# A change to a kernel

A Trainium2 kernel in raw Bass. Each change is traced through the code before it is run; then its result is given, and at the end why.

## The inputs

From the reference program:

~~~python
D_MODEL = 1024
BATCH = 1
SEQ = 256
DEPTH = 1
D_MIX = D_MODEL
D_A = D_MIX // 2
D_B = D_MIX - D_A
HEAD_CH = 64
N_HEADS_A = D_A // HEAD_CH
N_HEADS_B = D_B // HEAD_CH
CONV_A_WIDTH = 3
CONV_B_WIDTH = 31
D_IN = 3 * D_A + 2 * D_B
N_GROUPS = 4
EXPERTS_PER_GROUP = 8
N_EXPERTS = N_GROUPS * EXPERTS_PER_GROUP
TOP_K_IN_GROUP = 2
D_EXPERT = D_MODEL // 2
EPS = 1e-6
DEPTH_2 = 2
CHUNK = 64
HEAD_DIM = 64
H_A = 8
LEFT_CHUNKS = 8
REL_MAX = 256
H_B = 4
H_C = 8
H_IDX = 4
D_IDX = 64
TOPK_MAX = 256
H_X = 4
MEM_LEN = 256
D_FF = -(-8 * D_MODEL // (3 * 256)) * 256
QB = 128
ROPE_THETA = 10000.0
W_A = H_A * HEAD_DIM
W_B = H_B * 2 * HEAD_DIM
W_C = H_C * HEAD_DIM
IN_SPLITS = (W_A, W_A, W_A, W_B, W_B, W_B, W_C, W_C, W_C, H_IDX * D_IDX, D_IDX, H_IDX, 3 * D_MODEL)
N_IN = 3 * W_A + 3 * W_B + 3 * W_C + H_IDX * D_IDX + D_IDX + H_IDX + 3 * D_MODEL
REL_TABLE = CHUNK + REL_MAX
_drawn_inputs = setup_inputs
def setup_inputs(seed=0):
    out = dict(first_inputs(seed))
    for name, value in second_inputs(seed + 1).items():
        if name != "x":
            out[name + "_2"] = value
    return out
def setup_inputs(seed=0):
    import zlib
    import numpy as np
    out = dict(_drawn_inputs(seed))
    spreads = {}
    factors = {'b_route_group': 8.0, 'b_route_expert': 3.048, 'norm_cross_2': 6.014, 'mem_norm_2': 4.153}
    for name, (base, spread) in spreads.items():
        noise = np.random.default_rng([zlib.crc32(name.encode()), seed]).standard_normal(out[name].shape)
        drawn = base * np.exp(spread * noise) if base else spread * noise
        out[name] = __import__('jax').numpy.asarray(drawn.astype(out[name].dtype))
    for name, factor in factors.items():
        out[name] = (out[name] * factor).astype(out[name].dtype)
    return out
~~~

## The kernel

This version passes the check below. Parts that the changes do not touch are left out, as marked.

~~~python
from contextlib import ExitStack
import numpy as np
import concourse.bass as bass
from concourse import mybir
F32 = mybir.dt.float32
F32R = mybir.dt.float32r
I32 = mybir.dt.int32
ALU = mybir.AluOpType
ACT = mybir.ActivationFunctionType
AX = mybir.AxisListType
P = 128
SEQ = 256
D = 1024
KD = D // P
# ... lines 15 to 22 left out
N_EXPERTS = N_GROUPS * PER_GROUP
PAIRS = N_EXPERTS // 2
D_EXPERT = 512
SLOTS = 64
MAX_PASSES = SEQ // SLOTS
# ... lines 28 to 38 left out
RAW = 3
PARTS = 4
LAST_ROWS = 3
PIECE = 4096
# ... lines 43 to 142 left out
def with_splits(work):
# ... lines 144 to 147 left out
    for w in work:
# ... lines 149 to 180 left out
        held = w[0] in ("gates", "probs", "scores", "turn", "apply", "cross_q", "square_b", "sums", "evac", "rope", "index_product", "subln_sums") or (w[0] == "exp" and w[1] >= 24)
# ... lines 182 to 213 left out
        elif kind in ("proj", "proj_v"):
# ... lines 215 to 251 left out
        at[name] = (d, before[d])
        before[d] += 1
def build(nc, x, mem, cst, vec1, vec2, relpad, w_in, w_out, w1, w3, w2, w_in_2, w_up_a, w_up_b, w_up_c,
# ... lines 255 to 264 left out
    with ExitStack() as ctx:
        def sb(name, shape, dt=F32):
            return ctx.enter_context(nc.sbuf_tensor(name, shape, dt))
        def sem(name):
            return ctx.enter_context(nc.semaphore(name))
        def view(t, at, *dims):
            n = int(np.prod(dims))
            ap = t[:, at:at + n]
            if len(dims) == 2:
                return ap.rearrange("p (a b) -> p a b", a=dims[0])
            if len(dims) == 3:
                return ap.rearrange("p (a b c) -> p a b c", a=dims[0], b=dims[1])
            return ap
# ... lines 278 to 286 stand in the diff
        hs = sb("hs", [P, 2 * KD * SEQ])
        consts = sb("consts", [P, N_CONST])
        memT = sb("memT", [P, KD, SEQ])
        std = sb("std", [P, SEQ])
        rstd = sb("rstd", [P, SEQ])
        eps = sb("eps", [P, 1])
        v1 = sb("v1", [P, N_VEC1])
        v2 = sb("v2", [P, N_VEC2])
# ... lines 295 to 297 left out
        with ExitStack() as experts:
            moe_parts = experts.enter_context(nc.sbuf_tensor("moe_parts", [P, 2 * TT * D + TT * 4 * SLOTS + 2 * SEQ + 2 * D], F32R))
        big = sb("big", [P, 24 * SEQ])
        qk = sb("qk", [P, 16 * SEQ])
# ... lines 302 to 312 left out
        rtok = sb("rtok", [P, 16])
# ... lines 314 to 335 left out
        spare = [wp[:, 0:PIECE], hs[:]]
# ... lines 337 to 348 left out
        ysb_at = 0
        ysb_hi, ysb_lo = view(moe_parts, 0, D), view(moe_parts, D, D)
        htok_hi, htok_lo = view(moe_parts, 2 * D, TT, D), view(moe_parts, (2 + TT) * D, TT, D)
# ... lines 352 to 357 stand in the diff
        hid = view(qk, D, D_EXPERT)
        hidT = view(qk, D + D_EXPERT, 4, P)
        xs = outs[:, 0:2].rearrange("p a k n -> p (a k) n")
        gates = view(big, 0, 24, SEQ)
        heads = {n: view(qk, 4 * SEQ * i, 4, SEQ) for i, n in enumerate(("qa", "ka", "qb", "kb"))}
# ... lines 363 to 373 left out
        def small(*dims):
            n = int(np.prod(dims))
            at = used[0]
# ... lines 377 to 393 left out
        rank = small(TT, N_EXPERTS)
        count, most, more = small(2, 1), small(1), small(2, MAX_PASSES)
# ... lines 396 to 401 stand in the diff
        (ident_in, up_half, consts_in, mem_in, squares_a, x_in, vec1_in, vec2_in, turned, sq_ready, sums_done, std_ready,
         dve_chain, pad_ready, conv_a_ready, yb_part, centred, silu_b, y_part, xg_half, x_squares, x_summed, half_done, gate_half,
          sig_half, ua_copied, mem_squares, mem_ready, mix_sums, mix_root, c_squares, b_squares, factor_ready, heads_turned, bank_out,
# ... lines 405 to 411 stand in the diff
         h_hi_ready, h_lo_ready, gates_ready, held, conv_ready, shifted, kx_ready, mixed_ready, silu_ready,
         layer_chain, last_chain, otok_ready, out_done, xg_ready, sums8_ready, tok_ready, xo_bank, gate_ready,
         x_bank, dn_bank, both_ready, squares_x,
         act_ready, gate_scaled, keys_done, last_squares,
         last_sums, last_turned, tok_out_ready) = (sem(n) for n in (
            "ident_in up_half consts_in mem_in squares_a x_in vec1_in vec2_in turned sq_ready sums_done std_ready "
            "dve_chain pad_ready conv_a_ready yb_part centred silu_b y_part xg_half x_squares x_summed half_done gate_half "
            "sig_half ua_copied mem_squares mem_ready mix_sums mix_root c_squares b_squares factor_ready heads_turned bank_out "
# ... lines 420 to 426 stand in the diff
            "h_hi_ready h_lo_ready gates_ready held conv_ready shifted kx_ready mixed_ready silu_ready "
            "layer_chain last_chain otok_ready out_done xg_ready sums8_ready tok_ready xo_bank gate_ready "
            "x_bank dn_bank both_ready squares_x "
            "act_ready gate_scaled keys_done last_squares last_sums last_turned tok_out_ready").split())
        def duo(name):
            return psum[:, seats[name][0], :]
# ... lines 433 to 454 left out
        def rotate(eng, r, l):
# ... lines 456 to 459 left out
            for at in range(0, P, 32):
                eng.dma_start(turned_sines[at:at + 32], sines[at ^ 32:(at ^ 32) + 32]
                              ).then_inc(rot_odd if r % 2 else rot_even, 16)
        def rotation_in(eng, r, l):
            if r % 2:
                eng.wait_ge(rot_odd, (l * 2 + r // 2 + 1) * 64)
# ... lines 466 to 472 stand in the diff
            eng.wait_ge(raw_full[i % RAW], (l * a_layer + so_far) * 16)
        def product_done(eng, i, l):
            if is_split(LAYER_PIECES[i]):
                eng.wait_ge(chunk_used, l * N_CHUNKS + SPLIT_THROUGH[i] + PARTS)
            else:
                eng.wait_ge(direct_done, l * N_DIRECT + DIRECT_THROUGH[i])
        def parts_ready(eng, n, l, before=0):
# ... lines 480 to 483 left out
        def low_part(eng, n, l):
            eng.wait_ge(w_hi_ready, l * N_CHUNKS + n + 1)
            if eng is nc.gpsimd:
                eng.sem_inc(held, 1)
# ... lines 488 to 523 left out
        w1_v, w3_v, w2_v = moe_ap(w1), moe_ap(w3), moe_ap(w2)
# ... lines 525 to 537 left out
        def _(sp):
# ... lines 539 to 565 left out
            def load_w2(q):
                load(q, w2_v, 4, ring_at[2], full_at[2])
            def following(first):
                with sp.Fori(0, PAIRS // 2 - 1) as i:
                    for odd in (1, 0):
                        n = first + i * 2 + (2 - odd)
                        sp.wait_ge(w1_done, n + 1)
                        load_w1(i * 2 + (3 - odd), 1 - odd)
                        sp.wait_ge(w3_done, n + 1)
                        load_w3(i * 2 + (2 - odd))
                        sp.wait_ge(w2_done, n + 1)
                        load_w2(i * 2 + (2 - odd))
# ... lines 578 to 584 stand in the diff
            load_w3(0)
            sp.wait_ge(bank_out, 4)
            load_w2(0)
# ... lines 588 to 595 left out
            n_pass = sp.value_load(passes[0:1, 0:1], min_val=1, max_val=MAX_PASSES)
            n_more = sp.value_load(passes[0:1, 1:2], min_val=0, max_val=MAX_PASSES - 1)
            with sp.If(n_more):
                with sp.Fori(1, n_pass) as p:
                    first = p * PAIRS
                    sp.wait_ge(w1_done, first)
                    load_w1(0, 0)
                    sp.wait_ge(w3_done, first + 1)
                    load_w3(0)
                    sp.wait_ge(w2_done, first + 1)
                    load_w2(0)
                    sp.wait_ge(w1_done, first + 1)
                    load_w1(1, 1)
# ... lines 609 to 616 stand in the diff
                        if l == 0:
                            sp.wait_ge(both_ready, 1)
                        else:
                            sp.wait_ge(h_lo_ready, l * N_FRESH)
                            sp.dma_start(v2[:], vec2[l:l + 1].rearrange("a p n -> (a p) n")).then_inc(vec2_in, 16)
# ... lines 622 to 627 stand in the diff
                        return w[bass.ds(l, 1)].rearrange("a (k p) n -> (a p) k n", p=P)
                    if kind == "in":
                        _, at, n = piece
                        dst, src = view(slot, 0, KD, n), rows(w_in_2, KD)[:, :, at:at + n]
                    elif kind == "up":
                        w = (w_up_a, w_up_b, w_up_c)[piece[1]]
                        dst, src = view(slot, 0, 4, D), rows(w, 4)
                    elif kind == "out":
                        a = piece[1] * HALF
                        dst, src = view(slot, 0, KD, HALF), rows(w_out_2, KD)[:, :, a:a + HALF]
# ... lines 638 to 643 left out
                    elif kind == "gu":
# ... lines 645 to 647 left out
                        sp.dma_start(dst[:, :, 0, :], src[:, :, 0, :]).then_inc(raw_full[j % RAW], 16)
# ... lines 649 to 652 left out
                    sp.dma_start(dst, src).then_inc(raw_full[j % RAW], 16)
# ... lines 654 to 664 left out
        def _(pe):
# ... lines 666 to 692 left out
            def head_sums(name, first):
                enter(pe, name)
                for t in range(TT):
                    for k in range(4):
                        at = (t * 4 + k) * 2
# ... lines 698 to 700 left out
            def head_factors(name, half):
                pe.wait_ge(factor_ready, half + 1)
                enter(pe, name)
                for t in range(TT):
                    for k in range(4):
                        at = (t * 4 + k) * 2
# ... lines 707 to 751 left out
            def layer_sums(which, l):
                at = {"mix": 0, "cross": 1, "ffn": 2}[which]
# ... lines 754 to 794 left out
            def first_project(i, name, l):
# ... lines 796 to 825 left out
                products(3, slice(0, KD), [w_hi], h_lo, KD - 1).then_inc(chunk_used, 1)
# ... lines 827 to 900 left out
            last.then_inc(ranks_done, 1)
            pe.wait_ge(passes_ready, 1)
# ... lines 903 to 908 stand in the diff
                for half, d in enumerate((0, 3)):
                    pe.wait_ge(scat_added, n * 2 + half + 1)
                    g = view(psum[:, d, :], 0, 4, SEQ)
# ... lines 912 to 918 left out
            def turn_weights(pair, duos):
                pe.wait_ge(sel_ready, duos + 1)
# ... lines 921 to 923 left out
                pe.wait_ge(share_ready, duos + 1)
                for e in range(2):
                    rows, expert = slice(e * SLOTS, (e + 1) * SLOTS), pair * 2 + e
                    for t in range(TT):
                        last = mm(psum[rows, 1, SEQ:SEQ + 2], chosen[:, t, expert * SLOTS:(expert + 1) * SLOTS],
                                  share[:, t, expert, :], start=(t == 0), stop=(t == TT - 1),
                                  skip_group_check=True)
                last.then_inc(selT_done, 1)
            def scatter(n, at, half):
                d = (0, 3)[half]
                pe.wait_ge(ysb_ready, n * 2 + half + 1)
                pe.wait_ge(scat_added, n * 2 + half + 1)
                for k in range(4):
                    kk = half * 4 + k
                    for part in (ysb_hi, ysb_lo):
# ... lines 939 to 965 stand in the diff
                    last = pe.transpose(psum[:, 2, f * P:(f + 1) * P], hid[:, f * P:(f + 1) * P], ident)
                last.then_inc(hidT_done, 1)
                scatter(n, 1 - pair, 1)
                if pair == 0:
                    turn_weights(1, duos)
                elif more_follow:
# ... lines 972 to 998 stand in the diff
                    for t in range(TT):
                        last = mm(duo("dn_0")[:, 2 * t:2 * t + 2], sq[:, k, t * P:(t + 1) * P], c("mean_model")[:, 0:2],
                                  start=(k == 0 and t == 0), stop=(k == KD - 1), skip_group_check=True)
# ... lines 1002 to 1009 left out
            def last_banks(l):
                for j in range(4):
                    for o in (2 * j, 2 * j + 1):
                        to = view(duo(f"dn_{o // 4}"), 0, 4, SEQ)[:, o % 4, :]
                        for k in range(KF - LAST_ROWS, KF):
# ... lines 1015 to 1018 left out
                            last = mm(to, lo[:, o, :], act_hi[:, k, :], start=False, stop=(k == KF - 1),
                                      skip_group_check=True)
# ... lines 1021 to 1027 left out
            for l in range(LAYERS):
                for w in WORK:
# ... lines 1030 to 1034 left out
                    elif kind == "proj_v":
                        i, name = w[1], f"p_{w[2]}"
                        enter(pe, name, l)
                        for o in range(4):
# ... lines 1039 to 1041 left out
                            for t in range(TT):
                                to = duo(name)[:, t * 512:(t + 1) * 512]
                                for j in range(2):
# ... lines 1045 to 1048 left out
                                    last = mm(to, h_lo[:, k, tok], hi[:, j, :], start=False, stop=(k == KD - 1),
                                              skip_group_check=True)
                            last.then_inc(chunk_used, 1)
# ... lines 1052 to 1061 left out
                    elif kind == "index_product":
# ... lines 1063 to 1067 left out
                        for h in range(4):
                            cc, r = h // 2, h % 2
                            rows = slice(64 * r, 64 * r + 64)
# ... lines 1071 to 1081 left out
                    elif kind == "scores":
# ... lines 1083 to 1094 left out
                        for r in range(2):
                            rows = slice(64 * r, 64 * r + 64)
# ... lines 1097 to 1099 left out
                    elif kind == "turn":
# ... lines 1101 to 1103 left out
                        at = 0
# ... lines 1105 to 1110 left out
                    elif kind == "apply":
# ... lines 1112 to 1122 left out
                        else:
                            v = vx if ukind == "X" else vals[:, 0]
                            for r in range(2):
                                for kt in range(nt):
                                    at = r * nt + kt
# ... lines 1128 to 1204 left out
                    elif kind == "down":
# ... lines 1206 to 1218 left out
                        for o in range(KD):
                            to = view(duo(f"dn_{o // 4}"), 0, 4, SEQ)[:, o % 4, :]
                            mm(to, hi[:, o, :], act_hi[:, k, :], start=(k == 0 and o % 2 == 0), stop=False,
                               skip_group_check=True)
                            mm(to, hi[:, o, :], act_lo[:, k, :], start=False, stop=False, skip_group_check=True)
                            last = mm(to, lo[:, o, :], act_hi[:, k, :], start=False, stop=(k == KF - 1),
                                      skip_group_check=True)
# ... lines 1226 to 1229 left out
                        else:
                            pe.wait_ge(dn_bank, l * 4 + 4)
                            pe.sem_inc(chunk_used, 1)
        @block.scalar
        def _(act_e):
            nca = nc.scalar
            def f(out_ap, in_ap, func, **kw):
                return nca.activation(out_ap, in_ap, func, **kw)
            def copy(out_ap, in_ap):
                return nca.activation(out_ap, in_ap, ACT.Copy)
            for d in range(DUOS):
                act_e.sem_inc(duo_free[d], 1)
            for half in range(2):
                act_e.wait_ge(xg_half, half + 1)
                copy(xT[:, half * 4:half * 4 + 4, :], view(duo(f"x{half}"), 0, 4, SEQ)).then_inc(free_of(f"x{half}"), 1)
# ... lines 1245 to 1255 left out
            copy(ua[:, :, PAD_A:PAD_A + SEQ], view(duo("win2"), 0, 4, SEQ)).then_inc(free_of("win2"), 1)
            for half in range(2):
                act_e.wait_ge(turned, half + 3)
                copy(mem_raw[:, half * 4:half * 4 + 4, :], view(duo(f"mem{half}"), 0, 4, SEQ)).then_inc(free_of(f"mem{half}"), 1)
# ... lines 1260 to 1273 left out
            for k in range(4):
                act_e.wait_ge(yb_part, k + 1)
                f(yT[:, 4 + k, :], cb[:, k, :], ACT.Silu, bias=g1("ln_b")[:, k:k + 1]).then_inc(silu_b, 1)
# ... lines 1277 to 1302 left out
            n_pass = act_e.value_load(passes[0:1, 0:1], min_val=1, max_val=MAX_PASSES)
            def gathered_tokens(duos):
                for half, d in enumerate((0, 3)):
                    act_e.wait_ge(gathered, duos * 2 + half + 1)
                    copy(xs[:, half * 4:half * 4 + 4, :], view(psum[:, d, :], 0, 4, SEQ)).then_inc(xs_ready, 1)
            def combination(n, pair):
# ... lines 1309 to 1327 stand in the diff
                with act_e.Fori(0, PAIRS // 2 - 1) as q:
                    for pair in range(2):
                        turn(p * PAIRS + q * 2 + pair, p * (PAIRS // 2) + q, pair, True)
                for pair in range(2):
                    turn(p * PAIRS + (PAIRS - 2 + pair), p * (PAIRS // 2) + (PAIRS // 2 - 1), pair, False)
            for l in range(LAYERS):
                for w in WORK_SPLIT:
                    kind = w[0]
                    if kind == "split":
                        n = w[1]
# ... lines 1338 to 1340 left out
                        act_e.wait_ge(chunk_used, l * N_CHUNKS + PARTS + buffer_user(n) + 1)
                        copy(chunk_part(w_hi, n), chunk_raw(n)).then_inc(w_hi_ready, 1)
                    elif kind == "norm":
                        which = w[1]
# ... lines 1345 to 1350 stand in the diff
                        elif which == "cross":
                            product_done(act_e, 20, l)
                        for k in range(KD):
                            if k % 2 == 0:
                                act_e.wait_ge(x_bank, l * 12 + BANKS[which] + k // 2 + 1)
                            f(h_hi[:, k, :], xT[:, k, :], ACT.Copy, scale=gain[:, k:k + 1]).then_inc(h_hi_ready, 1)
                    elif w == ("square", "mix") and l == 0:
                        for k in range(KD):
                            last = f(sq[:, k, :], xT[:, k, :], ACT.Square, scale=g1("norm_final")[:, k:k + 1])
# ... lines 1360 to 1366 left out
                    elif kind == "root":
                        act_e.wait_ge(sums_done, l * 4 + (1 if w[1] == "mix" else 4))
# ... lines 1369 to 1378 left out
                    elif kind == "proj_v":
# ... lines 1380 to 1382 left out
                        for t in range(TT):
                            last = f(values[name][:, t, :], duo(f"p_{name}")[:, t * HALF:(t + 1) * HALF], ACT.Copy,
                                     scale=tok_mix[:, t:t + 1])
                        last.then_inc(free_of(f"p_{name}"), 1)
                    elif kind == "index_proj":
# ... lines 1388 to 1390 left out
                        copy(score[64:128, :], duo("p_idx")[64:128, 512:768]).then_inc(idx_raw, 1)
                    elif kind == "gates":
                        if w[3] == 3:
# ... lines 1394 to 1396 left out
                            f(part, part, ACT.Tanh, scale=0.5).then_inc(gates_ready, 1)
# ... lines 1398 to 1405 left out
                    elif kind == "turn":
# ... lines 1407 to 1410 left out
                        copy(probsT[:, u % 2, 0:n], duo(f"u_{u}")[:, 0:n]).then_inc(probsT_ready, 1)
# ... lines 1412 to 1462 left out
        def _(v):
# ... lines 1464 to 1492 left out
            def gate_inputs(half):
# ... lines 1494 to 1500 left out
                if half:
                    v.sem_inc(free_of("win0"), 1)
                    v.sem_inc(free_of("win1"), 1)
# ... lines 1504 to 1535 left out
            v.sem_inc(conv_ready, 1)
            convolve(yT[:, 0:4], ua, range(TAPS_A), g1("conv_a"), None, range(4))
            v.wait_ge(mix_sums, 2)
            v.tensor_tensor(cb, cb, spread(duo("ln_mean")[:, 0:SEQ], 4), ALU.subtract).then_inc(centred, 1)
            v.wait_ge(centred, 1)
            v.sem_inc(free_of("ln_mean"), 1)
# ... lines 1542 to 1546 left out
            v.sem_inc(free_of("ln_var"), 1)
            link(v.reciprocal(ln_r, std[:]))
            v.wait_ge(mix_root, 3)
            v.sem_inc(free_of("hs0"), 1)
# ... lines 1551 to 1554 left out
            def head_norm(half):
# ... lines 1556 to 1562 left out
                v.sem_inc(free_of(f"heads{half}"), 1)
# ... lines 1564 to 1571 left out
            v.wait_ge(mix_root, 4)
            v.sem_inc(free_of("hs1"), 1)
# ... lines 1574 to 1579 stand in the diff
            v.tensor_tensor(both[:], g1("norm_final"), g2("norm_mix"), ALU.mult).then_inc(both_ready, 1)
            def token_lows(half):
                for t in range(TT):
                    v.wait_ge(htok_hi_ready, half * TT + t + 1)
                    part = slice(half * 64, half * 64 + 64)
                    v.tensor_tensor(htok_lo[:, t, :].rearrange("q (k p) -> q k p", k=KD)[:, :, part],
                                    duo(f"tok{t}")[:, half * 512:half * 512 + 512].rearrange("q (p k) -> q k p", k=KD),
                                    htok_hi[:, t, :].rearrange("q (k p) -> q k p", k=KD)[:, :, part].bitcast(F32),
                                    ALU.subtract).then_inc(htok_ready, 1)
# ... lines 1589 to 1598 left out
            v.sem_inc(free_of("wout1"), 1)
# ... lines 1600 to 1619 left out
            v.tensor_tensor(gexp, lg, bc(gmax, G), ALU.subtract).then_inc(gneg_ready, 1)
# ... lines 1621 to 1630 left out
            v.tensor_tensor(d12, m2, m1, ALU.subtract).then_inc(d12_ready, 1)
# ... lines 1632 to 1641 left out
            for t in range(TT):
                v.sem_inc(free_of(f"tok{t}"), 1)
# ... lines 1644 to 1647 left out
            v.sem_inc(free_of("wout0"), 1)
# ... lines 1649 to 1663 left out
            v.sem_inc(scat_added, 2)
# ... lines 1665 to 1674 left out
            link(v.tensor_tensor(wsum, wsum, fc, ALU.add))
            link(v.tensor_tensor(combine.rearrange("p (t g) e -> p t g e", t=TT), gone4,
# ... lines 1677 to 1691 stand in the diff
                                       psum[:, 1, 512:1024].rearrange("s (p f) -> s f p", f=4), slot_norm[:, pair:pair + 1],
                                       silu1.rearrange("s (p f) -> s f p", f=4), ALU.mult, ALU.mult).then_inc(hid_ready, 1)
                add_scattered(n)
                if pair == 0 and more_follow:
# ... lines 1696 to 1706 stand in the diff
                        turn(q, p * PAIRS + q * 2 + pair, p * (PAIRS // 2) + q, pair, True)
                for pair in range(2):
                    turn(PAIRS // 2 - 1, p * PAIRS + (PAIRS - 2 + pair), p * (PAIRS // 2) + (PAIRS // 2 - 1), pair, False)
                v.tensor_scalar(rank, rank, -float(SLOTS), None, ALU.add).then_inc(shifted, 1)
                v.wait_ge(shifted, p + 1)
                v.wait_ge(selT_done, p * PAIRS + (PAIRS + 1))
                choose(0)
                weigh(0, p * (PAIRS // 2) + PAIRS // 2)
            link, linked = linker(v, layer_chain)
            def add_bank(which, j, l):
                if which == "mix" and l == 0:
                    source = psum[:, (0, 3)[j // 2], (j % 2) * 512:(j % 2) * 512 + 512]
                    v.wait_ge(scat_done, n_pass * (PAIRS * 2) + (j // 2 + 1))
                elif which == "mix":
                    source = duo(f"dn_{j // 2}")[:, (j % 2) * 512:(j % 2) * 512 + 512]
                    v.wait_ge(dn_bank, (l - 1) * 4 + j + 1)
                elif which == "cross":
                    source = duo(f"out_{j // 2}")[:, (j % 2) * 512:(j % 2) * 512 + 512]
                    v.wait_ge(chunk_used, l * N_CHUNKS + PARTS + SPLIT_THROUGH[19 + j // 2] - 2 + 2 * (j % 2))
                else:
                    source = duo(f"xo_{j // 2}")[:, (j % 2) * 512:(j % 2) * 512 + 512]
                    v.wait_ge(xo_bank, l * 4 + j + 1)
                part = xT[:, 2 * j:2 * j + 2, :]
                v.tensor_tensor(part, part, source.rearrange("p (k n) -> p k n", k=2), ALU.add).then_inc(x_bank, 1)
                if j % 2:
                    v.wait_ge(x_bank, l * 12 + BANKS[which] + j + 1)
                    if which == "mix" and l == 0:
                        v.sem_inc(scat_added, 1)
                    else:
                        name = {"mix": "dn", "cross": "out", "ffn": "xo"}[which]
                        v.sem_inc(free_of(f"{name}_{j // 2}"), 1)
            for l in range(LAYERS):
                for w in WORK_SPLIT:
# ... lines 1740 to 1743 left out
                    elif w == ("tree", "mix") and l == 0:
# ... lines 1745 to 1750 left out
                            v.scalar_tensor_tensor(sums8[:], sums_x, EPS, sums_z, ALU.mult, ALU.add).then_inc(sums8_ready, 1)
                    elif kind == "tree":
# ... lines 1753 to 1760 stand in the diff
                        gain = mix_gain(l) if which == "mix" else g2(f"norm_{which}")
                        v.wait_ge(h_hi_ready, l * N_FRESH + FRESH[which] + k + 1)
                        v.scalar_tensor_tensor(h_lo[:, k, :], xT[:, k, :], gain[:, k:k + 1], h_hi[:, k, :].bitcast(F32),
                                               ALU.mult, ALU.subtract).then_inc(h_lo_ready, 1)
                    elif w == ("sums", "cross"):
                        v.wait_ge(std_ready, l * 4 + 3)
                        v.sem_inc(free_of("l_cross"), 1)
                        link(v.reciprocal(tok_cross, tok_std[:, 0:4:2]))
                    elif kind == "root":
                        v.wait_ge(std_ready, l * 4 + (1 if w[1] == "mix" else 4))
                        v.sem_inc(free_of(f"l_{w[1]}"), 1)
# ... lines 1772 to 1804 left out
                    elif kind == "gates" and w[3] % 2:
                        i, g, half = w[1], w[2], w[3] // 2
                        name = "g_0" if g < 2 else "g_2"
                        v.wait_ge(chunk_used, l * N_CHUNKS + SPLIT_THROUGH[i] + PARTS - 2 + 2 * half)
# ... lines 1809 to 1811 left out
                        if half and g in (1, 5):
                            v.wait_ge(gate_scaled, (l * 6 + g) * 2 + 2)
                            v.sem_inc(free_of(name), 1)
# ... lines 1815 to 1923 left out
                    elif kind == "gate_up":
                        i = w[2]
                        product_done(v, w[1], l)
                        scale = rstd[:].unsqueeze(1).broadcast_to([P, 2, SEQ])
# ... lines 1928 to 1955 left out
def constants():
# ... lines 1957 to 1964 left out
    turn = np.zeros((P, P), f)
# ... lines 1966 to 1979 left out
def kernel(x, norm_mix_g, w_in, conv_a_w, conv_b_w, conv_b_bias, ln_b_g, ln_b_b, beta_a, beta_b, w_out,
# ... lines 1981 to 1986 left out
    def cols(a):
# ... lines 1988 to 1990 left out
    def rows(a):
# ... lines 1992 to 2020 left out
~~~

## The check

Each version is built for the chip and then run in the instruction-level simulator with its race detector on. The run must end, and the outputs must be finite and agree with the reference within bounds. A version can fail by a data race, a semaphore race, a deadlock, NaN or inf, wrong values, a read of memory that it has not written, or a refusal by the build. The simulator fills memory that was never written with NaN and refuses most reads of bytes that still belong to an earlier tile.

## Change 1, to the kernel above

~~~diff
--- before.py
+++ after.py
@@ -278,9 +278,10 @@
         psum = ctx.enter_context(nc.psum_tensor("psum", [P, DUOS, DUO], F32))
         with ExitStack() as first_block:
             ring = first_block.enter_context(nc.sbuf_tensor("ring", [P, RING, PIECE], F32))
-        raw = sb("raw", [P, RAW, PIECE])
+        raw_a = sb("raw_a", [P, RAW - 1, PIECE])
+        w_lo = sb("w_lo", [P, PARTS, KD * P], F32R)
         w_hi = sb("w_hi", [P, PARTS, KD * P], F32R)
-        w_lo = sb("w_lo", [P, PARTS, KD * P], F32R)
+        raw_b = sb("raw_b", [P, PIECE])
         h_hi = sb("h_hi", [P, KD, SEQ], F32R)
         h_lo = sb("h_lo", [P, KD, SEQ], F32R)
         xT = sb("xT", [P, KD, SEQ])
@@ -352,6 +353,7 @@
         sel_at = (2 + 2 * TT) * D
         sel = view(moe_parts, sel_at, TT, 4 * SLOTS)
         selT = view(moe_parts, sel_at + TT * 4 * SLOTS, 2, SEQ)
+        early = view(qk, 2 * D + D_EXPERT, D_EXPERT)
         slot_share, slot_norm = rtok[:, 12:16:2], rtok[:, 13:16:2]
         share = view(qiT.rearrange("p k n -> p (k n)"), 0, TT, 4 * 2).rearrange("p t (e c) -> p t e c", c=2)
         silu1 = view(qk, 2 * D, D_EXPERT)
@@ -396,6 +398,7 @@
         ring_full = [sem(f"ring_full{i}") for i in range(RING)]
         moe_full = [sem(f"moe_full{i}") for i in range(RING)]
         spare_full = [sem(f"spare_full{i}") for i in range(2)]
+        late_full = [sem(f"late_full{i}") for i in range(2)]
         duo_free = [sem(f"duo_free{i}") for i in range(DUOS)]
         piece_done = sem("piece_done")
         raw_full = [sem(f"raw_full{i}") for i in range(RAW)]
@@ -405,7 +408,7 @@
           x_new, hf_ready, f_squares, tok_turned, tok_sums, tok_r_ready,
          logits_done, gexp_ready, gneg_ready, d12_ready, e12_ready, member_ready, ranks_done, passes_ready,
          sel_ready, share_ready, gathered, xs_ready, selT_done, selT_ready, htok_hi_ready, htok_ready, w1_done, w3_done, silu1_ready, hid_ready, hidT_done, hidT_ready,
-         w2_done, ysb_hi_ready, ysb_ready, scat_done, scat_added,
+         w2_done, w2_part, early_copied, ysb_hi_ready, ysb_ready, scat_done, scat_added,
          lam_dot, lam_exp, rot_even, rot_odd, rope_tmp, rope_ready, idx_raw, wi_turned, idx_done, relu_ready, selneg_ready,
          scores_done, rowmax_ready, exp_ready, probs_ready, probsT_done, probsT_ready, attn_done, subln_ready,
          direct_done, chunk_used, w_hi_ready, w_lo_ready, w_lo_pool_ready, act_hi_ready, act_lo_ready, h_half,
@@ -420,7 +423,7 @@
             "x_new hf_ready f_squares tok_turned tok_sums tok_r_ready "
             "logits_done gexp_ready gneg_ready d12_ready e12_ready member_ready ranks_done passes_ready "
             "sel_ready share_ready gathered xs_ready selT_done selT_ready htok_hi_ready htok_ready w1_done w3_done silu1_ready hid_ready hidT_done hidT_ready "
-            "w2_done ysb_hi_ready ysb_ready scat_done scat_added "
+            "w2_done w2_part early_copied ysb_hi_ready ysb_ready scat_done scat_added "
             "lam_dot lam_exp rot_even rot_odd rope_tmp rope_ready idx_raw wi_turned idx_done relu_ready selneg_ready "
             "scores_done rowmax_ready exp_ready probs_ready probsT_done probsT_ready attn_done subln_ready "
             "direct_done chunk_used w_hi_ready w_lo_ready w_lo_pool_ready act_hi_ready act_lo_ready h_half "
@@ -466,7 +469,7 @@
             else:
                 eng.wait_ge(rot_even, (l * 3 + r // 2 + 1) * 64)
         def raw_of(i):
-            return raw[:, i % RAW, :]
+            return raw_a[:, i % RAW, :] if i % RAW < RAW - 1 else raw_b[:]
         def raw_arrived(eng, i, l):
             so_far = sum(LOADS[j] for j in range(i % RAW, i + 1, RAW))
             a_layer = sum(LOADS[j] for j in range(i % RAW, N_LAYER, RAW))
@@ -578,7 +581,11 @@
                 sp.wait_ge(w3_done, first + PAIRS)
                 load_w3(PAIRS - 1)
                 sp.wait_ge(w2_done, first + PAIRS)
-                load_w2(PAIRS - 1)
+                for part in range(2):
+                    for e in range(2):
+                        f = slice(2 * part, 2 * part + 2)
+                        sp.dma_start(view(ring[:, 4 + e, :], 0, 4, D)[:, f, :], w2_v[2 * PAIRS - 2 + e, :, f, :]
+                                     ).then_inc(late_full[part], 16)
             done_piece(sp, 1)
             load_w1(0, 0)
             done_piece(sp, 3)
@@ -609,8 +616,6 @@
                     following(first)
             sp.wait_ge(w1_done, n_pass * PAIRS + 1)
             sp.sem_inc(held, 1)
-            sp.wait_ge(w3_done, n_pass * PAIRS + 1)
-            sp.sem_inc(held, 1)
             for l in range(LAYERS):
                 for j, piece in enumerate(LAYER_PIECES):
                     if j == 0:
@@ -622,6 +627,9 @@
                         window = bass.AP(relpad.tensor, l * (8 * REL_ROW), [[1, P], [REL_ROW, 8], [1, SEQ]])
                         sp.dma_start(win[:], window).then_inc(vec2_in, 16)
                     raw_free(sp, j, l)
+                    if l == 0 and j == RAW - 1:
+                        sp.sem_inc(held, 1)
+                        sp.wait_ge(w2_done, n_pass * PAIRS + 1)
                     slot = raw_of(j)
                     kind = piece[0]
                     def rows(w, k):
@@ -903,6 +911,7 @@
             n_pass = pe.value_load(passes[0:1, 0:1], min_val=1, max_val=MAX_PASSES)
             for credit in (w1_done, w3_done, w2_done):
                 pe.sem_inc(credit, 1)
+            pe.sem_inc(chunk_used, PARTS)
             pe.wait_ge(htok_ready, 2 * TT)
             def gather(n, duos):
                 pe.wait_ge(sel_ready, duos + 1)
@@ -939,27 +948,35 @@
                         last = mm(view(psum[:, d, :], 0, 4, SEQ)[:, k, :], part[:, kk * P:(kk + 1) * P], selT[:, at, :],
                                   start=(part is ysb_hi), stop=(part is ysb_lo))
                 last.then_inc(scat_done, 1)
-            def turn(n, duos, pair, more_follow):
+            def expand(places, pair, d, bank):
+                for k in range(KD):
+                    for e in range(2):
+                        rows = slice(e * SLOTS, (e + 1) * SLOTS)
+                        cols = slice(pair * P + e * SLOTS, pair * P + (e + 1) * SLOTS)
+                        last = mm(psum[rows, d, bank * 512:bank * 512 + 512], xs[:, k, cols],
+                                  view(places[e], 0, KD, D_EXPERT)[:, k, :],
+                                  start=(k == 0), stop=(k == KD - 1), skip_group_check=True)
+                return last
+            def first_weights(duos, pair, d, bank):
+                for e in range(2):
+                    if pair == 0:
+                        pe.wait_ge(moe_full[e], duos * 16 + 16)
+                    else:
+                        pe.wait_ge(spare_full[e], duos * 16 + 16)
+                places = spare if pair else [ring[:, 0, :], ring[:, 1, :]]
+                expand(places, pair, d, bank).then_inc(w1_done, 1)
+            def turn(n, p, duos, pair, more_follow):
                 if pair == 0:
                     pe.wait_ge(xs_ready, duos * 2 + 2)
                 pe.wait_ge(selT_ready, n + 2)
-                for at, bank, done in ((0, 0, w1_done), (2, 1, w3_done)):
-                    places = [ring[:, at, :], ring[:, at + 1, :]] if at or pair == 0 else spare
-                    for e in range(2):
-                        if at:
-                            pe.wait_ge(moe_full[at + e], n * 16 + 16)
-                        elif pair == 0:
-                            pe.wait_ge(moe_full[e], duos * 16 + 16)
-                        else:
-                            pe.wait_ge(spare_full[e], duos * 16 + 16)
-                    for k in range(KD):
-                        for e in range(2):
-                            rows = slice(e * SLOTS, (e + 1) * SLOTS)
-                            cols = slice(pair * P + e * SLOTS, pair * P + (e + 1) * SLOTS)
-                            last = mm(psum[rows, 1, bank * 512:bank * 512 + 512], xs[:, k, cols],
-                                      view(places[e], 0, KD, D_EXPERT)[:, k, :],
-                                      start=(k == 0), stop=(k == KD - 1), skip_group_check=True)
-                    last.then_inc(done, 1)
+                if pair == 0 or more_follow:
+                    first_weights(duos, pair, 1, 0)
+                if pair == 0 and not more_follow:
+                    pe.wait_ge(ysb_ready, n * 2 + 2)
+                    first_weights(duos, 1, 2, 1)
+                for e in range(2):
+                    pe.wait_ge(moe_full[2 + e], n * 16 + 16)
+                expand([ring[:, 2, :], ring[:, 3, :]], pair, 1, 1).then_inc(w3_done, 1)
                 scatter(n, 1 - pair, 0)
                 pe.wait_ge(hid_ready, n + 1)
                 for f in range(4):
@@ -972,27 +989,40 @@
                     gather(n + 1, duos + 1)
                     turn_weights(0, duos + 1)
                 pe.wait_ge(hidT_ready, n + 1)
-                for e in range(2):
-                    pe.wait_ge(moe_full[4 + e], n * 16 + 16)
-                for f in range(4):
-                    for half in range(2):
+                if pair == 0 and not more_follow:
+                    pe.wait_ge(early_copied, p + 1)
+                def contract(half, fs):
+                    for f in fs:
                         for e in range(2):
                             rows = slice(e * SLOTS, (e + 1) * SLOTS)
                             last = mm(psum[rows, 2, half * 512:half * 512 + 512], hidT[:, f, rows],
                                       view(ring[:, 4 + e, :], 0, 4, D)[:, f, half * 512:half * 512 + 512],
                                       start=(f == 0), stop=(f == 3), skip_group_check=True)
-                last.then_inc(w2_done, 1)
+                    return last
+                if pair == 0 or more_follow:
+                    for e in range(2):
+                        pe.wait_ge(moe_full[4 + e], (n - p) * 16 + 16)
+                    for f in range(4):
+                        for half in range(2):
+                            last = contract(half, [f])
+                    last.then_inc(w2_done, 1)
+                else:
+                    pe.wait_ge(late_full[0], p * 32 + 32)
+                    for half in range(2):
+                        contract(half, (0, 1))
+                    pe.wait_ge(late_full[1], p * 32 + 32)
+                    contract(0, (2, 3)).then_inc(w2_part, 1)
+                    contract(1, (2, 3)).then_inc(w2_done, 1)
             with pe.Fori(0, n_pass) as p:
                 gather(p * PAIRS, p * (PAIRS // 2))
                 turn_weights(0, p * (PAIRS // 2))
                 with pe.Fori(0, PAIRS // 2 - 1) as q:
                     for pair in range(2):
-                        turn(p * PAIRS + q * 2 + pair, p * (PAIRS // 2) + q, pair, True)
+                        turn(p * PAIRS + q * 2 + pair, p, p * (PAIRS // 2) + q, pair, True)
                 for pair in range(2):
-                    turn(p * PAIRS + (PAIRS - 2 + pair), p * (PAIRS // 2) + (PAIRS // 2 - 1), pair, False)
+                    turn(p * PAIRS + (PAIRS - 2 + pair), p, p * (PAIRS // 2) + (PAIRS // 2 - 1), pair, False)
             for half in range(2):
                 scatter(n_pass * PAIRS, 1, half)
-            pe.sem_inc(chunk_used, PARTS)
             def last_tokens(j):
                 pe.wait_ge(last_squares, j + 1)
                 for k in (2 * j, 2 * j + 1):
@@ -1309,19 +1339,27 @@
                 act_e.wait_ge(selT_done, n + 2)
                 copy(selT[:, pair, :], psum[:, 1, 0:SEQ])
                 copy(rtok[:, 12 + 2 * pair:14 + 2 * pair], psum[:, 1, SEQ:SEQ + 2]).then_inc(selT_ready, 1)
+            def outputs(half, pair):
+                part = slice(half * 512, half * 512 + 512)
+                f(ysb_hi[:, part], psum[:, 2, part], ACT.Copy, scale=slot_share[:, pair:pair + 1]).then_inc(ysb_hi_ready, 1)
             def turn(n, duos, pair, more_follow):
-                act_e.wait_ge(w1_done, n + 2)
-                f(silu1, psum[:, 1, 0:512], ACT.Silu, scale=slot_norm[:, pair:pair + 1]).then_inc(silu1_ready, 1)
+                act_e.wait_ge(w2_done, n + 1)
+                for half in range(2):
+                    outputs(half, 1 - pair)
+                if pair == 0 or more_follow:
+                    act_e.wait_ge(w1_done, n + 2)
+                    f(silu1, psum[:, 1, 0:512], ACT.Silu, scale=slot_norm[:, pair:pair + 1]).then_inc(silu1_ready, 1)
+                else:
+                    f(silu1, early, ACT.Silu, scale=slot_norm[:, pair:pair + 1]).then_inc(silu1_ready, 1)
+                if pair == 0 and not more_follow:
+                    act_e.wait_ge(w1_done, n + 3)
+                    copy(early, psum[:, 2, 512:1024]).then_inc(early_copied, 1)
                 act_e.wait_ge(hidT_done, n + 1)
                 copy(hidT, view(psum[:, 2, 0:512], 0, 4, P)).then_inc(hidT_ready, 1)
                 if pair == 1 and more_follow:
                     gathered_tokens(duos + 1)
                 if pair == 0 or more_follow:
                     combination(n + 1, 1 - pair)
-                act_e.wait_ge(w2_done, n + 2)
-                for half in range(2):
-                    part = slice(half * 512, half * 512 + 512)
-                    f(ysb_hi[:, part], psum[:, 2, part], ACT.Copy, scale=slot_share[:, pair:pair + 1]).then_inc(ysb_hi_ready, 1)
             with act_e.Fori(0, n_pass) as p:
                 gathered_tokens(p * (PAIRS // 2))
                 combination(p * PAIRS, 0)
@@ -1345,6 +1383,10 @@
                         gain = mix_gain(l) if which == "mix" else g2(f"norm_{which}")
                         if which == "mix":
                             if l == 0:
+                                act_e.wait_ge(w2_part, n_pass)
+                                outputs(0, 1)
+                                act_e.wait_ge(w2_done, n_pass * PAIRS + 1)
+                                outputs(1, 1)
                                 act_e.wait_ge(both_ready, 1)
                             else:
                                 act_e.wait_ge(vec2_in, l * 32 + 32)
@@ -1574,6 +1616,7 @@
             v.reciprocal(roots[:, 1, :], roots[:, 1, :]).then_inc(factor_ready, 1)
             v.wait_ge(silu_b, 4)
             head_norm(1)
+            v.memset(slot_share[:, 1:2], 0.0)
             v.memset(selT[:, 1, :].bitcast(F32), 0.0).then_inc(selT_ready, 1)
             v.sem_inc(selT_done, 1)
             v.wait_ge(vec2_in, 16)
@@ -1677,15 +1720,20 @@
                                  wsum.unsqueeze(2).broadcast_to(by_group), ALU.mult))
             v.tensor_copy(share[:, :, :, 1], tok_ffn.unsqueeze(2).broadcast_to([P, TT, 4]))
             weigh(0, 0)
-            for half in range(2):
-                v.memset(view(moe_parts, ysb_at, 2, D)[:, :, half * 512:half * 512 + 512].bitcast(F32), 0.0).then_inc(ysb_ready, 1)
             n_pass = v.value_load(passes[0:1, 0:1], min_val=1, max_val=MAX_PASSES)
             def add_scattered(n):
                 for half, d in enumerate((0, 3)):
                     v.wait_ge(scat_done, n * 2 + half + 1)
                     part = xT[:, half * 4:half * 4 + 4, :]
                     v.tensor_tensor(part, part, view(psum[:, d, :], 0, 4, SEQ), ALU.add).then_inc(scat_added, 1)
+            def output_lows(n, pair):
+                for half in range(2):
+                    part = slice(half * 512, half * 512 + 512)
+                    v.wait_ge(ysb_hi_ready, n * 2 + half + 1)
+                    v.scalar_tensor_tensor(ysb_lo[:, part], psum[:, 2, part], slot_share[:, pair:pair + 1],
+                                           ysb_hi[:, part].bitcast(F32), ALU.mult, ALU.subtract).then_inc(ysb_ready, 1)
             def turn(q, n, duos, pair, more_follow):
+                output_lows(n, 1 - pair)
                 v.wait_ge(silu1_ready, n + 1)
                 v.wait_ge(w3_done, n + 2)
                 v.scalar_tensor_tensor(hid.rearrange("s (f p) -> s f p", f=4),
@@ -1696,11 +1744,6 @@
                     v.wait_ge(selT_done, n + 3)
                     choose(q + 1)
                     weigh(q + 1, duos + 1)
-                for half in range(2):
-                    part = slice(half * 512, half * 512 + 512)
-                    v.wait_ge(ysb_hi_ready, n * 2 + half + 1)
-                    v.scalar_tensor_tensor(ysb_lo[:, part], psum[:, 2, part], slot_share[:, pair:pair + 1],
-                                           ysb_hi[:, part].bitcast(F32), ALU.mult, ALU.subtract).then_inc(ysb_ready, 1)
             with v.Fori(0, n_pass) as p:
                 with v.Fori(0, PAIRS // 2 - 1) as q:
                     for pair in range(2):
@@ -1753,8 +1796,13 @@
                         v.wait_ge(sq_ready, l * 4 + {"mix": 1, "cross": 3, "ffn": 4}[w[1]])
                         halved(sq, sums8[:]).then_inc(sums8_ready, 1)
                     elif kind == "x_bank":
-                        add_bank(w[1], w[2], l)
+                        if w[1] != "mix" or l:
+                            add_bank(w[1], w[2], l)
                     elif w == ("norm", "mix"):
+                        if l == 0:
+                            output_lows(n_pass * PAIRS, 1)
+                            for j in range(4):
+                                add_bank("mix", j, l)
                         v.wait_ge(vec2_in, l * 32 + 32)
                     elif kind == "h_low":
                         which, k = w[1], w[2]
~~~

### Trace

1. Hunks in diff order.
 - SBUF: `raw` becomes `raw_a` (2 pieces), `w_lo`, `w_hi`, `raw_b`.
 - `early` is a view of qk; `late_full[2]`, `w2_part`, `early_copied` are new semaphores; `raw_of` picks raw_a or raw_b.
 - SP: the last w2 of a pass goes in four DMAs on late_full; the w3_done wait before the layers goes; a w2_done wait comes before piece 2.
 - PE: the PARTS credit moves earlier; `expand`, `first_weights`, an early product in psum[:,2,512:1024], and a split last contraction.
 - ACT: `outputs` moves to the start of the next turn; the last pair's silu reads `early`; the last outputs move to the mix norm.
 - DVE: slot_share[:,1] is zeroed, the ysb memsets go, `output_lows` moves to the next turn, and the mix banks are added in the norm item.

2. Does the new order put a tensor under live ring bytes? `ring` lies in a closed ExitStack, so what follows reuses its 6 × 16 KiB. raw_a covers ring 0-1, w_lo ring 2, w_hi ring 3, raw_b ring 4, h_hi and h_lo (8 KiB each) ring 5. Total size is unchanged.
 - Raw pieces 0 and 1 wait `w1_done >= n_pass*PAIRS+1`. w1_done is m+2 after pair m, so this means pair PAIRS-2, the last reader of ring 0-1; the final pair reads `spare`.
 - Piece 2 waits w2_done at n_pass*PAIRS+1, the last contraction.
 - w_hi is written by ACT after its last turn, which waited hidT_done; those PE transposes follow the last w3 product. The PSUM page of the Trainium skill states that matmuls start and complete in program order. `low_part` waits w_hi_ready.
 - h_hi follows ACT's final w2_done wait. These overlays are ordered.

3. Can the early chunk_used credit let a split overwrite ring 3? The credit opens the buffers, but the ACT split stands after the turn loops, which have waited as in step 2. The printed lines close this.

4. Do the load counts match, taking 16 pairs? load_w2 runs 15 times a pass. `(n - p)*16+16` gives 16 at n=0, 240 at n=14, and 256 at p=1, n=16, the sixteenth load overall. The last pair waits late_full[part] at p*32+32, the full sum of two DMAs, so no partial count can satisfy it. The ring 4-5 load waits w2_done at first+16, pair 14's contraction; the next pass's load waits first+1, pair 15 of the pass before.

5. First trip, n=0. PE posts one credit each, so w2_done=1 and ACT runs outputs for pair 1: psum duo 2 scaled by the zeroed slot_share[:,1]. ysb becomes zero if duo 2 holds finite earlier values; its earlier users are in left-out lines. DVE produces the lows (psum*0 - 0), and ysb_ready reaches 2. PE does w1 and w3, then scatter(0) waits ysb_ready 1. selT[:,1] is zero. No cycle appears. The ACT read is late enough: ACT first waits `gathered`, which PE posts after htok_ready.

6. Middle trip, n=5. outputs wait w2_done 6, i.e. turn 4's contraction, after both scatters of turn 4 on PE, so ysb is free. DVE takes each half after ysb_hi_ready 11 and 12. hid follows on DVE, so hid_ready 6 orders the bank-4 transposes after both engines' reads of that bank.

7. Bank questions in the last two turns. PE waits ysb_ready n*2+2 before writing bank 5 with the early product, so ACT and DVE have finished with it. ACT reads bank 5 into `early` while PE transposes in bank 4: different banks. PE waits early_copied p+1 before contracting into bank 5. At the tail, outputs(0,1) reads bank 4 after w2_part while PE writes bank 5. No conflict found. The final ysb_ready (2*n+2), scat_done (n_pass*32+1 and +2) and scat_added counts agree with what is posted.

8. Who orders `early` itself? ACT copies it in turn 14 and reads it in turn 15. In turn 15 ACT first waits w2_done n+1=16; turn 14's contraction posts the sixteenth count after PE waited early_copied. That closes the same-engine read.

9. The same silu has a second input: `scale=slot_norm[:, 1:2]`, rtok column 15. Its writer is ACT's own `copy(rtok[:, 12 + 2 * pair:14 + 2 * pair], ...).then_inc(selT_ready, 1)` in combination(15, 1), last in turn 14. The old silu waited w1_done n+2, and PE posted that only after `pe.wait_ge(selT_ready, n + 2)`, so the copy was proved complete. In the new last turn that wait is gone. Does another wait replace it? ACT's sequence is: copy to rtok, wait w2_done 16, two outputs, silu.

10. Testing w2_done 16: turn 14's contraction waited hidT_ready 15, early_copied and moe_full. hidT_ready 15 comes from a copy before combination. PE's wait on selT_ready 17 opens turn 15, after turn 14's w2_done. So 16 can be reached while the rtok copy has not run, and says nothing of its completion. The outputs have no waits of their own, and their slot_share[:,0] came from the earlier combination. Before the silu, PE's selT_ready wait in turn 15 feeds w3_done and scat_done, which DVE awaits, not ACT.

11. Does ACT's FIFO supply the order? It orders issue. The vector page of the Trainium skill reports that without a semaphore a same-engine read-after-write of a [P,1] scalar is stale, naming also a ScalarE accumulator output used as the next `scale`. Two outputs stand between here, so stale bytes on silicon are doubtful, but no semaphore edge exists. The kernel treats such edges as needed: rank is followed by `then_inc(shifted, 1)` and a wait on `shifted` by the same engine, and `link` chains others. DVE's own slot_norm read is covered by w3_done.

12. The unordered pair is met in every pass, at its last pair, whatever the timing: ACT's write of rtok[:,14:16] against ACT's read of column 15. Counts, overlays and banks otherwise close; unseen duo 2 contents are the lesser risk. The forecast is a race report on that scale operand, with some doubt whether the detector lets in-order activations with two others between them pass.

Verdict before the run: it fails with a data race (chance of passing: 42 in 100).

### Result

The version failed with a data race.

~~~text
RaceCondition: Single-core race (core 0)
READ(rtok) without proper synchronization with prior op WRITE(rtok) which is Activation instruction #144, but this READ is only synchronized with Activation instructions through #142.
Prior Instruction I-9746 : ACT Activation out=[dt.float32@rtok_set+14:[[16, 128], [1, 2]]] in=[dt.float32@psum_set+1280:[[4096, 128], [1, 2]], 0, 1, 0] func=ActivationFunctionType.Copy  update:S[selT_ready]++1
Current Instruction I-9750 : ACT Activation out=[dt.float32@qk_set+2048:[[4096, 128], [1, 512]]] in=[dt.float32@qk_set+2560:[[4096, 128], [1, 512]], 0, dt.float32@rtok_set+15:[[16, 128], [2, 1]], 0] func=ActivationFunctionType.Silu  update:S[silu1_ready]++1
~~~

## Why change 1 failed

Another version passed the same check. Against the failing version (the hunks that bear on the fault; 5 others are left out):

~~~diff
--- before.py
+++ after.py
@@ -1350,6 +1351,8 @@
                     act_e.wait_ge(w1_done, n + 2)
                     f(silu1, psum[:, 1, 0:512], ACT.Silu, scale=slot_norm[:, pair:pair + 1]).then_inc(silu1_ready, 1)
                 else:
+                    act_e.wait_ge(early_copied, p + 1)
+                    act_e.wait_ge(selT_ready, n + 2)
                     f(silu1, early, ACT.Silu, scale=slot_norm[:, pair:pair + 1]).then_inc(silu1_ready, 1)
                 if pair == 0 and not more_follow:
                     act_e.wait_ge(w1_done, n + 3)
~~~

In the last turn of a pass (n=15 for the first, PAIRS being 16) ACT runs `f(silu1, early, ACT.Silu, scale=slot_norm[:, pair:pair + 1])`. `slot_norm[:, 1]` is rtok column 15, the operand `rtok_set+15` of I-9750. Its writer is I-9746, `copy(rtok[:, 12 + 2 * pair:14 + 2 * pair], ...)` from `combination(15, 1)` at the end of turn 14.

The original kernel waited `w1_done, n + 2`, posted by PE after `pe.wait_ge(selT_ready, n + 2)`, so that copy was complete. The change moves this product into turn 14 and drops the wait. What remains is `act_e.wait_ge(w2_done, n + 1)`, 16, posted by turn 14's contraction. PE had waited there on hidT_ready, which covers the hidT copy, likely the #142 named; the selT and rtok copies follow, and #144 is the rtok write.

The repair's `act_e.wait_ge(selT_ready, n + 2)` asks for 17: one DVE memset plus combinations 0 to 15. It is a real edge and cures the fault. The `early_copied` wait restates what w2_done already ordered. The message's rule: a same-engine read needs a wait or an explicit drain that proves the write complete.

Chip: unclear. The Trainium skill's vector-engine page reports stale scalars between consecutive operations, and two outputs stand between here.

The trace in hindsight. Steps 9 and 10 decided it; step 11 judged the missing edge correctly, and the message confirms the pair and the column.

Step 2 is false in "this means pair PAIRS-2". By its own m+2, pair 14 leaves w1_done at 16 in the first pass; the awaited 17 is pair 15's early product. The closure survives, because PE issues pair 14's product before that one and matmuls complete in order.

Step 5 left the earlier contents of duo 2 open, on left-out lines. The printed hunk of the passing version does not touch the zeroed slot_share or the first outputs, but its other 5 hunks are left out, so what is shown here does not settle that doubt. The doubt whether the detector accepts in-order activations with two others between them is settled: it does not.

To carry over. When a product moves to an earlier turn and its consumer loses a wait, list every operand that wait covered, per-partition scale columns written by the same engine included, and find the semaphore that now proves each write complete.
